# A change to a kernel

A Trainium2 kernel in raw Bass. Each change is traced through the code before it is run; then its result is given, and at the end why.

## The inputs

From the reference program:

~~~python
D_MODEL = 1024
BATCH = 1
SEQ = 256
DEPTH = 2
CTX_LEN = 256
GRID_W = 64
POOL_WIDTH = 512
POOL_WINDOWS = (2, 4, 8, 16)
POOL_GROUPS = len(POOL_WINDOWS)
POOL_GC = POOL_WIDTH // POOL_GROUPS
N_HEADS = 4
HEAD_DIM = 64
V_DIM = 2 * HEAD_DIM
QK_WIDTH = N_HEADS * 2 * HEAD_DIM
ATTN_WIDTH = N_HEADS * V_DIM
MIX_WIDTH = POOL_WIDTH + ATTN_WIDTH
IN_WIDTH = POOL_WIDTH + 2 * QK_WIDTH + ATTN_WIDTH
ROT_AXIS = HEAD_DIM // 2
ROPE_BASE = 10000.0
D_FF = 4 * D_MODEL
Q_BLOCK = 128
N_ADA = 6
EPS = 1e-6
N_EVEN = (DEPTH + 1) // 2
N_ODD = DEPTH // 2
A_HEADS = 8
A_HEAD_DIM = 64
A_WIDTH = A_HEADS * A_HEAD_DIM
MOBA_BLOCK = 256
MOBA_TOPK = 3
Q_CHUNK = 64
ROPE_THETA = 10000.0
B_HEADS = 8
B_HEAD_K = 32
B_HEAD_V = 64
B_KEY_WIDTH = B_HEADS * B_HEAD_K
B_VAL_WIDTH = B_HEADS * B_HEAD_V
GLA_GATE_RANK = 16
GLA_GATE_NORM = 16.0
GLA_CHUNK = 64
MIX_WIDTH_2 = A_WIDTH + B_VAL_WIDTH
EVEN_PROJ = 3 * A_WIDTH + 2 * B_KEY_WIDTH + B_VAL_WIDTH + GLA_GATE_RANK + B_VAL_WIDTH
def setup_inputs(seed=0):
    out = dict(first_inputs(seed))
    for name, value in second_inputs(seed + 1).items():
        if name != "x":
            out[name + "_2"] = value
    return out
def setup_inputs(seed=0):
    import zlib
    import numpy as np
    out = dict(_drawn_inputs(seed))
    spreads = {}
    factors = {'g_mix': 3.302,
     'lam_q2': 2.757,
     'lam_k2': 3.224,
     'g_subln': 4.524,
     'ffn_norm_g_2': 5.909,
     'final_norm_g_2': 22.885,
     'ev_gla_norm_g_2': 3.064,
     'od_b_a_2': 200.0,
     'od_b_x_2': 200.0,
     'od_w_in_2': 26.432,
     'od_conv_w_2': 27.096,
     'od_conv_b_2': 64.0,
     'od_w_a_2': 64.0,
     'od_w_x_2': 64.0,
     'od_lambda_2': 64.0,
     'od_w_out_2': 26.504,
     'ffn_conv_b_2': 3.389}
    for name, (base, spread) in spreads.items():
        noise = np.random.default_rng([zlib.crc32(name.encode()), seed]).standard_normal(out[name].shape)
        drawn = base * np.exp(spread * noise) if base else spread * noise
        out[name] = __import__('jax').numpy.asarray(drawn.astype(out[name].dtype))
    for name, factor in factors.items():
        out[name] = (out[name] * factor).astype(out[name].dtype)
    return out
~~~

## The kernel

This version passes the check below. Parts that the changes do not touch are left out, as marked.

~~~python
import concourse.bass as bass
from concourse import mybir
from contextlib import ExitStack
import math
import numpy as np
F32 = mybir.dt.float32
F32R = mybir.dt.float32r
I32 = mybir.dt.int32
ALU = mybir.AluOpType
ACT = mybir.ActivationFunctionType
AX_X = mybir.AxisListType.X
P = 128
D = 1024
KT = D // P
SEQ = 256
# ... lines 16 to 24 left out
N_OD, N_RG, N_ODOUT = 140, 145, 150
N_GATE = [144, 147, 148, 149]
# ... lines 27 to 34 left out
VEC = {}
V_COLS = 0
# ... lines 37 to 44 left out
    VEC[_name] = V_COLS
# ... lines 46 to 48 left out
class Steps:
    def __init__(self, eng, sem):
        self.eng, self.sem, self.n, self.loop = eng, sem, 0, None
    def step(self, ins):
        ins.then_inc(self.sem, 1)
        self.n += 1
        return ins
    def join(self):
        self.eng.wait_ge(self.sem, self.n if self.loop is None else self.loop[0] * self.loop[1] + self.n)
# ... lines 58 to 64 left out
def build_program(nc, w_stream, w_ada, x_in, vec_in, cst_in, pool_mats, gla_masks, gla_sums, w_pool, w_gk, w_gk2,
                  out):
    ctx = ExitStack()
    with ctx:
# ... lines 69 to 94 left out
        vec = place("vec", [P, V_COLS])
# ... lines 96 to 102 left out
        KB = 1024
# ... lines 104 to 133 left out
        xr = place("xr", [P, KT, SEQ], at=r_base + 8 * KB)
        rg_r = place("rg_r", [P, KT, SEQ], at=r_base + 16 * KB)
        rg_i = place("rg_i", [P, KT, SEQ], at=r_base + 24 * KB)
# ... lines 137 to 162 left out
        rg_t = place("rg_t", [P, KT, SEQ], at=g_base + 24 * KB)
        ps = ctx.enter_context(nc.psum_tensor("ps", [P, 8, 512], F32))
# ... lines 165 to 167 left out
        hi_ready, lo_ready, gemm_done, psum_free = sem("hi_ready"), sem("lo_ready"), sem("gemm_done"), sem("psum_free")
        half_hi, half_lo, half_used = sem("half_hi"), sem("half_lo"), sem("half_used")
# ... lines 170 to 210 left out
        xc0, xc_done, xc_hi, gate_act = (
            sem("xc0"), sem("xc_done"), sem("xc_hi"), sem("gate_act"))
        gg_ready, mean2, rbc_copied = sem("gg_ready"), sem("mean2"), sem("rbc_copied")
        lam_e, lam_c, sig_r, sig_i, rg_exp, rg_s, rg_sqrt, rg_y, rg_yhi, rg_ylo, rg_log = (
            sem("lam_e"), sem("lam_c"), sem("sig_r"), sem("sig_i"), sem("rg_exp"), sem("rg_s"), sem("rg_sqrt"),
            sem("rg_y"), sem("rg_yhi"), sem("rg_ylo"), sem("rg_log"))
        out_ready, stored = sem("out_ready"), sem("stored")
        eps_set = sem("eps_set")
        act_step, dve_step = sem("act_step"), sem("dve_step")
        def V(name, i=0, n=1):
            return vec[:, VEC[name] + i:VEC[name] + i + n]
# ... lines 222 to 226 left out
        def bcl(ap, n):
            return ap.rearrange("p (m o) -> p m o", o=1).broadcast_to([ap.shape[0], ap.shape[1], n])
        S_EPS, S_STD, S_RS, S_MAX, S_Z, S_R, S_NLAM, S_GS = 0, 1, 5, 9, 25, 33, 41, 43
        S_SQRT, S_LE, S_LAMP, S_OSS, S_OSTD, S_ORS = 45, 49, 53, 64, 80, 96
        def sm(c, n=1):
            return small[:, c:c + n]
        S2 = place("small2", [P, 64])
# ... lines 234 to 261 left out
        def _(sp):
# ... lines 263 to 265 left out
            sp.dma_start(vec[:, :], vec_in).then_inc(vec_in_s, 16)
# ... lines 267 to 274 left out
            for n in range(4, 8):
                sp.wait_ge(lo_ready, n - 3)
                sp.dma_start(w_raw[:, n % 4, :], w_stream[n]).then_inc(raw_in[n % 4], 16)
            with sp.Fori(2, N_CHUNKS // 4) as it:
                for r in range(4):
                    sp.wait_ge(lo_ready, it * 4 + (r - 3))
                    sp.dma_start(w_raw[:, r, :], w_stream[bass.ds(it * 4 + r, 1)].rearrange("a p n -> p (a n)"))\
                        .then_inc(raw_in[r], 16)
            for n in range(N_CHUNKS // 4 * 4, N_CHUNKS):
                sp.wait_ge(lo_ready, n - 3)
# ... lines 285 to 290 left out
        def _(pool):
            pool.memset(sm(S_EPS), EPS).then_inc(eps_set, 1)
# ... lines 293 to 317 left out
            pool.wait_ge(psum_free, N_WIN[1])
# ... lines 319 to 326 left out
            pool.wait_ge(psum_free, N_EV)
# ... lines 328 to 338 left out
            for j in range(4):
                t = slice(2 * j, 2 * j + 2)
                pool.wait_ge(x_final, j + 1)
                PT(x[:, t, 0:SEQ], x[:, t, 0:SEQ], bcl(V("g_final", 2 * j, 2), SEQ), ALU.mult).then_inc(x_final, 1)
# ... lines 343 to 353 left out
            for c in range(4):
                pool.wait_ge(xc_hi, c + 1)
                t = slice(2 * c, 2 * c + 2)
                PT(xr_lo[:, t, :], xr[:, t, :], xr_hi[:, t, :].bitcast(F32), ALU.subtract).then_inc(g_ready, 2)
            ffn_products(1)
        @block.tensor
        def _(pe):
# ... lines 361 to 363 left out
            def start_chunk(n, at, free=None):
                pe.wait_ge(half_lo, at(n + 1))
                if isinstance(free, tuple):
                    pe.wait_ge(*free)
                elif n >= 2 and free != 0:
                    pe.wait_ge(psum_free, at(n - 1 if free is None else free))
            def gemm_f(n, hi, lo, cols, ready, at=same, bank=None, free=None, middle=None, late=None):
                start_chunk(n, at, free)
                s = n % 2
                bank = 2 * s if bank is None else bank
                for k in range(KT):
                    if k == KT // 2:
                        pe.wait_ge(lo_ready, at(n + 1))
# ... lines 377 to 390 left out
                last.then_inc(gemm_done, 1)
            def gemm_f_pair(n, hi, lo, cols, ready, at=same, free=(None, None), early=KT - 2,
                            middle=None, after=None):
                def part(n, ks, c=None):
                    s = n % 2
                    for k in ks:
                        if k == KT // 2:
                            pe.wait_ge(lo_ready, at(n + 1))
# ... lines 399 to 416 left out
                for c in range(2):
                    part(n + c, range(early, KT)).then_inc(gemm_done, 1)
            def gemm_1(n, middle, bank, free):
                start_chunk(n, same, free)
                pe.wait_ge(lo_ready, n + 1)
# ... lines 422 to 433 left out
                last.then_inc(gemm_done, 1)
# ... lines 435 to 438 left out
            def gemm_t(n, tiles, ready=None, bank=None, free=None, middle=None):
# ... lines 440 to 443 left out
                bank = 2 * s if bank is None else bank
                for i in range(tiles):
                    o = ps[:, bank + i // 2, (i % 2) * CH:(i % 2 + 1) * CH]
                    t = slice(i * P, (i + 1) * P)
                    for k in range(KT):
                        if i == 0 and k == KT // 2:
                            pe.wait_ge(lo_ready, n + 1)
# ... lines 451 to 457 left out
                last.then_inc(gemm_done, 1)
# ... lines 459 to 596 left out
            def first_tile(k, n):
                pe.wait_ge(h_ready, k + 1)
                if k == 0:
                    pe.wait_ge(half_lo, n + 1)
                if k == KT // 2:
                    pe.wait_ge(lo_ready, n + 1)
# ... lines 603 to 610 left out
                if k == KT - 1:
                    last.then_inc(gemm_done, 1)
# ... lines 613 to 650 left out
            for l in range(2):
                n0 = N_WIN[l]
                hr = (h_ready, H0[f"win{l}"])
                for c in range(8):
                    n = n0 + c
                    bank, free = (2 * (n % 3), n - 2) if l == 0 else (None, None)
# ... lines 657 to 669 left out
                pe.wait_ge(psum_free, n0 + 8)
# ... lines 671 to 833 left out
            def ev_out(c, ks):
                n = N_EVOUT + c
                s = n % 2
                for k in ks:
                    if k == 0:
                        pe.wait_ge(half_lo, n + 1)
                    if k == KT // 2:
                        pe.wait_ge(lo_ready, n + 1)
# ... lines 842 to 849 left out
                    if k == KT - 1:
                        last.then_inc(gemm_done, 1)
# ... lines 852 to 857 left out
            moba("V", 3)
# ... lines 859 to 878 left out
                            gemm_f(n, h_hi, h_lo, slice(0, SEQ), None)
                        elif c == 8:
                            gemm_f_pair(n, g_hi, g_lo, slice(0, SEQ), (g_ready, G0[f"ffn{l}"] + 8 * third))
                        elif c > 9:
                            gemm_f(n, g_hi, g_lo, slice(0, SEQ), None)
            ffn(0)
            for n in range(N_OD, N_RG):
                if n == N_OD:
                    gemm_f(n, h_hi, h_lo, slice(0, SEQ), (h_ready, H0["od"]), **norm_inside(6))
                else:
# ... lines 889 to 899 stand in the diff
                        o = ps[:, 4 * (1 - w) + b, m * SEQ:(m + 1) * SEQ]
                        for kk in range(2):
                            k = 2 * b + kk
                            wh, wl = w_hi[:, s, k, m * P:(m + 1) * P], w_lo[:, s, k, m * P:(m + 1) * P]
                            mm(o, wh, xr_hi[:, k, :], start=(kk == 0), stop=False)
                            mm(o, wh, xr_lo[:, k, :], start=False, stop=False)
                            last = mm(o, wl, xr_hi[:, k, :], start=False, stop=(kk == 1))
# ... lines 907 to 913 stand in the diff
            gemm_f_pair(N_ODOUT, xr_hi, xr_lo, slice(0, SEQ), (rg_ylo, 0), early=KT // 2)
            for c in (2, 3):
                gemm_f(N_ODOUT + c, xr_hi, xr_lo, slice(0, SEQ), None)
            ffn(1)
            norm(8)
        @block.scalar
        def _(act):
            A = nc.scalar.activation
            own = Steps(act, act_step)
            def same(n):
                return n
            def split_hi(n, at=same, it=None, per=0, parts=(0, 1)):
                if n >= N_CHUNKS:
                    return
                w = 16 * (n // 4 + 1)
                for part in parts:
                    if part == 0:
                        act.wait_ge(raw_in[n % 4], w if it is None else it * (per * 4) + w)
                    if n >= 2:
                        act.wait_ge((half_used, gemm_done)[part], at(n - 1))
                    k = slice(part * KT // 2, (part + 1) * KT // 2)
                    A(w_hi[:, n % 2, k, :].rearrange("p k n -> p (k n)"), w_raw[:, n % 4, k.start * CH:k.stop * CH], ACT.Copy)\
                        .then_inc((half_hi, hi_ready)[part], 1)
            def squares(k, j, n=None):
                w = NORMS[k][3]
                if n is not None:
                    act.wait_ge(psum_free, n + 1)
                if j == 3:
                    act.wait_ge(sq_used, 3 * k + 1)
                dst = acc2[:, :, 0:w] if j == 0 else sq[:, j % 2, :, 0:w]
                if NORMS[k][0] == "raw2":
                    for i in range(2):
                        A(dst[:, i, 0:SEQ], x[:, 2 * j + i, 0:SEQ], ACT.Square, scale=V("g_final", 2 * j + i))
                    A(dst[:, :, SEQ:ALLT], x[:, 2 * j:2 * j + 2, 0:SEQ], ACT.Square).then_inc(sq_done, 1)
                    return
                A(dst, x[:, 2 * j:2 * j + 2, 0:w], ACT.Square).then_inc(sq_done, 1)
            def raw_hi(k, j):
                if k == 4 and j == 0:
                    act.wait_ge(gg_ready, 1)
                for t in (2 * j, 2 * j + 1):
                    A(h_hi[:, t, 0:SEQ], x[:, t, 0:SEQ], ACT.Copy, scale=raw_gain(k, t)).then_inc(norm_hi, 1)
            def rstd_copy(k):
                act.wait_ge(rbc_ready, k + 1)
                w = NORMS[k][3]
                A(acc2[:, 0, 0:w], ps[:, 5, 0:w], ACT.Copy).then_inc(rbc_copied, 1)
            def norm_root(k):
                w = NORMS[k][3]
                A(sm(S_SQRT), sm(S_EPS), ACT.Sqrt)
                if NORMS[k][0] == "raw2":
                    act.wait_ge(mean2, 1)
                    A(small[:, S_STD:S_STD + 4], S2[:, S2_M:S2_M + 4], ACT.Sqrt).then_inc(std_ready, 1)
                    return
                act.wait_ge(ss_done, k + 1)
                A(small[:, S_STD:S_STD + w // P], ps[:, 4, 0:w // P], ACT.Sqrt, bias=sm(S_EPS), scale=1.0 / D)\
# ... lines 968 to 996 left out
            def attention(units, u0, q0, l):
                def exponentials(i):
# ... lines 999 to 1002 left out
                    for a in range(2):
                        last = A(prob[:, u % 2, a, 0:w], ps[:, 2 + 2 * (u % 3) + a, 0:w], ACT.Exp,
                                 bias=sm(S_MAX + 2 * (u % 4) + a), scale=0.125, accum_out=sm(S_Z + 2 * (u % 2) + a))
# ... lines 1006 to 1018 left out
                def out_hi(q):
                    act.wait_ge(oT_done, q + 1)
                    qt = units[4 * (q - q0)][0]
                    A(h_hi[:, 4:8, qt * P:(qt + 1) * P], ps[:, 4 + q - q0, :].rearrange("p (h t) -> p h t", h=4), ACT.Copy,
                      scale=small[:, S_GS + l:S_GS + l + 1]).then_inc(ohi_ready, 1)
# ... lines 1024 to 1048 left out
            A(c_win[:, :, C_ZERO:C_ZERO + 2], V("c", 0, 16).rearrange("p (k s) -> p k s", s=2), ACT.Silu).then_inc(c_ready, 1)
            norm_root(0)
            act.wait_ge(lam_sum, 1)
            A(sm(S_LE, 4), ps[:, 0, 0:4], ACT.Exp).then_inc(lam_exp, 1)
            A(S2[:, 0:8], V("lam_od", 0, 8), ACT.Abs).then_inc(lam_e, 1)
            act.wait_ge(lam_e, 1)
            A(S2[:, 0:8], S2[:, 0:8], ACT.Exp, scale=-1.0).then_inc(lam_e, 1)
# ... lines 1056 to 1070 left out
            for l in range(2):
# ... lines 1072 to 1086 left out
                def quarter(it, q):
                    def at(n):
                        return n + per * q if it is None else it * per + n
                    for c in range(8):
# ... lines 1091 to 1099 left out
                        if c < 4:
                            up = 16 * l + 4 * q + c + 1 if it is None else it * 4 + (16 * l + c + 1)
                            act.wait_ge(gemm_done, at(n + 1))
# ... lines 1103 to 1108 left out
                        if it is None and c >= 4:
                            if l:
                                act.wait_ge(psum_free, n + per * q + 1)
# ... lines 1112 to 1145 left out
            def decays(lv):
# ... lines 1147 to 1149 left out
                A(dec[:, lv % 2, :, :].rearrange("p g t -> p (g t)"), ps[:, 6, :], ACT.Exp, scale=1.0 / 16).then_inc(l_dec, 1)
# ... lines 1151 to 1179 left out
            def gla_hi(half):
                act.wait_ge(b_oT, half + 1)
                for i in range(2):
                    last = A(h_hi[:, 2 + 2 * half + i, SEQ:ALLT], ps[:, 4 + half, i * SEQ:(i + 1) * SEQ], ACT.Copy,
                             scale=V("g_gla", 2 * half + i))
                last.then_inc(b_hi, 1)
            for c in range(12):
                n = N_EV + c
                if c == 1:
# ... lines 1189 to 1192 left out
                    A(gl_e[:, :], gl_e[:, :], ACT.Exp, scale=-1.0).then_inc(e_ready, 1)
                    act.wait_ge(e_ready, 2)
                    A(gl_e[:, :], gl_e[:, :], ACT.Ln, bias=1.0).then_inc(l_ready, 1)
# ... lines 1196 to 1203 left out
                if c in EV_ROPE:
                    act.wait_ge(gemm_done, n + 1)
# ... lines 1206 to 1211 left out
                elif c in EV_TOKENS:
                    act.wait_ge(gemm_done, n + 1)
                    dst, c0 = {4: (bv, 0), 5: (bv, 1), 6: (av, 0), 9: (av, 1), 10: (bgate, 0), 11: (bgate, 1)}[c]
                    for t in range(2):
                        last = A(dst[:, t, c0 * CH:(c0 + 1) * CH], ps[:, ev_bank(c), t * CH:(t + 1) * CH],
                                 ACT.Silu if c in EV_GATE else ACT.Copy, scale=sm(S_RS + t))
                    last.then_inc(ev_free[c % 2], 1)
                split_hi(n + 2, parts=(1,))
# ... lines 1220 to 1224 left out
            for c in range(4):
                split_hi(N_EVOUT + c + 2, parts=(0,))
                if c < 3:
                    split_hi(N_EVOUT + c + 2, parts=(1,))
                squares(5, c, N_EVOUT + c)
                raw_hi(5, c)
            def ffn(l):
                k = 5 + 2 * l
                split_hi(N_FFN[l] + 1, parts=(1,))
                norm_root(k)
                for third in range(3):
# ... lines 1236 to 1242 left out
                    for c in range(12):
                        n = N_FFN[l] + 12 * third + c
                        ends = third == 2 and c >= 8
                        split_hi(n + 2, parts=(0,))
                        if c == 0 and third == 0:
                            rstd_copy(k)
# ... lines 1249 to 1252 left out
                        if not (ends and c == 11):
                            split_hi(n + 2, parts=(1,))
                        if c in (2, 4, 6):
                            product_hi(c // 2 - 1)
                        if c < 8:
                            act.wait_ge(psum_free, n + 1)
                            for m in range(2):
                                o = 64 * third + 32 * (c % 2) + 2 * (c // 2) + m
                                last = A(conv_y[:, c % 2, m, :], ffn_s[:, m, :], ACT.Identity, scale=V(f"ffn{l}", o + 16),
                                         bias=V(f"ffn{l}", o + 24))
                            last.then_inc(conv0, 1)
                        if ends:
                            squares(k + 1, c - 8, n)
                            if l == 0:
                                raw_hi(6, c - 8)
# ... lines 1268 to 1313 stand in the diff
            gelu(2, N_GATE[3])
            split_hi(N_GATE[3] + 2, parts=(1,))
            for c in range(4):
                split_hi(N_ODOUT + c + 2, parts=(0,))
                if c < 3:
                    split_hi(N_ODOUT + c + 2, parts=(1,))
                squares(7, c, N_ODOUT + c)
                raw_hi(7, c)
            ffn(1)
            norm_root(8)
        @block.vector
        def _(dve):
            TT, TS, STT, CP = nc.vector.tensor_tensor, nc.vector.tensor_scalar, nc.vector.scalar_tensor_tensor, nc.vector.tensor_copy
# ... lines 1327 to 1329 left out
            def split_lo(n, at=same, parts=(0, 1)):
                if n >= N_CHUNKS:
                    return
                for part in parts:
                    dve.wait_ge((half_hi, hi_ready)[part], at(n + 1))
                    k = slice(part * KT // 2, (part + 1) * KT // 2)
                    TT(w_lo[:, n % 2, k, :].rearrange("p k n -> p (k n)"), w_raw[:, n % 4, k.start * CH:k.stop * CH],
                       w_hi[:, n % 2, k, :].rearrange("p k n -> p (k n)").bitcast(F32), ALU.subtract)\
                        .then_inc((half_lo, lo_ready)[part], 1)
            def add_squares(k, j):
                w = NORMS[k][3]
                dve.wait_ge(sq_done, 4 * k + j + 1)
                if j == 3:
                    TT(sq[:, 1, 0, 0:w], sq[:, 1, 0, 0:w], sq[:, 1, 1, 0:w], ALU.add).then_inc(sq_last, 1)
# ... lines 1344 to 1346 left out
                TT(acc2[:, :, 0:w], acc2[:, :, 0:w], sq[:, j % 2, :, 0:w], ALU.add).then_inc(sq_used, 1)
                if j == 2:
                    dve.wait_ge(sq_used, 3 * k + 2)
                    TT(acc2[:, 0, 0:w], acc2[:, 0, 0:w], acc2[:, 1, 0:w], ALU.add).then_inc(sq_used, 1)
            def norm_diagonal(k):
# ... lines 1352 to 1354 left out
                own.join()
                TT(diag[:, 0:nt, :], bc(ident, nt), bcl(small[:, S_RS:S_RS + nt], P), ALU.mult).then_inc(diag_ready, 1)
            def raw_lo(k, j):
                for t in (2 * j, 2 * j + 1):
                    dve.wait_ge(norm_hi, KT * H_NORM[k] + t + 1)
                    STT(h_lo[:, t, 0:SEQ], x[:, t, 0:SEQ], raw_gain(k, t), h_hi[:, t, 0:SEQ].bitcast(F32), ALU.mult, ALU.subtract)\
# ... lines 1361 to 1366 left out
            def norm_apply(k, rows_at=None, rows_done=None):
                mode, p1, p2, w = NORMS[k]
                dve.wait_ge(rbc_ready, k + 1)
                if mode == "out":
                    for t in range(KT):
                        STT(y_out[:, t, 0:w], x[:, t, 0:w], V(p1, t), ps[:, 5, 0:w], ALU.mult, ALU.mult).then_inc(out_ready, 1)
# ... lines 1373 to 1394 left out
            def ada_rows(done):
                dve.wait_ge(ada_done, done)
                CP(rows[:, :], ps[:, 7, 0:CH]).then_inc(rows_ready, 1)
            def ada_columns(l, group, n, tile0, it=None, part=None):
                dve.wait_ge(col_done, group - 1 if it is None else it + (group - 1))
                dst = ada[:, l, tile0:tile0 + 2 * n, :] if it is None else ada[:, l, bass.ds(it * 2 * n + tile0, 2 * n), :]
                b0 = VEC[f"b_ada{l}"] + tile0
                bias = vec[:, b0:b0 + 2 * n] if it is None else vec[:, bass.ds(it * 2 * n + b0, 2 * n)]
# ... lines 1403 to 1427 left out
            def rope_add(dst, c, tmp, n):
                dve.wait_ge(psum_free, n + 1)
# ... lines 1430 to 1439 left out
            def attention(units, u0, q0, l):
                def maxima(i):
# ... lines 1442 to 1446 left out
                    TS(small[:, c:c + 2], small[:, c:c + 2], -0.125, None, ALU.mult).then_inc(nmax, 1)
# ... lines 1448 to 1466 left out
                def normed(q):
# ... lines 1468 to 1470 left out
                    TT(o_n[:, q % 2, :].rearrange("p (h d) -> p h d", h=4), o_raw[:, q - q0, :].rearrange("p (h d) -> p h d", h=4),
                       bcl(small[:, c:c + 4], P), ALU.mult).then_inc(on_ready, 1)
# ... lines 1473 to 1506 left out
            def gated(n, tile0, l, part, at=same):
                dve.wait_ge(gemm_done, at(n + 1))
# ... lines 1509 to 1514 left out
                last.then_inc(psum_free, 1)
            def added(n, tile0, at=same, freed=1):
                dve.wait_ge(gemm_done, at(n + 1))
                t = slice(tile0, tile0 + 2)
                TT(x[:, t, 0:SEQ], ps[:, 2 * (n % 2):2 * (n % 2) + 2, 0:SEQ], x[:, t, 0:SEQ], ALU.add).then_inc(psum_free, freed)
            dve.wait_ge(sq_done, 2)
            TT(acc2[:, :, :], acc2[:, :, :], sq[:, 1, :, :], ALU.add).then_inc(sq_used, 1)
# ... lines 1522 to 1532 left out
            TT(acc2[:, 0, :], acc2[:, 0, :], acc2[:, 1, :], ALU.add).then_inc(sq_used, 1)
# ... lines 1534 to 1537 left out
            TT(S2[:, S2_GG:S2_GG + KT], V("g_final", 0, KT), V("mix_g0", 0, KT), ALU.mult).then_inc(gg_ready, 1)
# ... lines 1539 to 1553 left out
            def first_raw(t):
# ... lines 1555 to 1557 left out
                for s in range(2):
                    c = slice(s * SEQ, (s + 1) * SEQ)
                    last = STT(h_raw[:, t % 2, c], x[:, t, c], mod[:, 0, 0, t, s:s + 1], ps[:, 5, c], ALU.mult, ALU.mult)
                last.then_inc(norm_raw, 1)
            def first_lo(t):
                dve.wait_ge(norm_hi, t + 1)
                for s in range(2):
                    c = slice(s * SEQ, (s + 1) * SEQ)
                    last = STT(h_lo[:, t, c], h_raw[:, t % 2, c], ada[:, 0, t, s:s + 1], h_hi[:, t, c].bitcast(F32), ALU.add,
# ... lines 1567 to 1572 left out
            split_lo(0, parts=(0,))
            first_lo(0)
            split_lo(1, parts=(0,))
# ... lines 1576 to 1578 left out
            split_lo(0, parts=(1,))
            for group in range(1, 4):
# ... lines 1581 to 1587 left out
                if group == 1:
                    split_lo(1, parts=(1,))
            def lambdas():
                dve.wait_ge(lam_exp, 1)
                for l in range(2):
                    own.step(TT(sm(S_NLAM + l), sm(S_LE + 2 * l + 1), sm(S_LE + 2 * l), ALU.subtract))
                    own.step(TS(sm(S_GS + l), V(f"g_sub{l}"), 1.0 - LAM_INIT[l], None, ALU.mult))
                    own.join()
                    own.step(TS(sm(S_NLAM + l), sm(S_NLAM + l), -LAM_INIT[l], None, ALU.add))
                dve.wait_ge(lam_e, 2)
                e_, s_, q_, p_ = S2[:, 0:8], S2[:, 24:32], S2[:, 32:40], S2[:, 40:48]
                def then(ins):
                    own.step(ins)
                    own.join()
                then(TS(s_, e_, 2.0, None, ALU.add))
                then(nc.vector.reciprocal(s_, s_))
                then(TT(s_, s_, e_, ALU.mult))
                then(TT(q_, s_, s_, ALU.mult))
                then(TS(p_, q_, 1.0 / 17, 1.0 / 15, ALU.mult, ALU.add))
                for k in (13, 11, 9, 7, 5, 3, 1):
                    then(TT(p_, p_, q_, ALU.mult))
                    then(TS(p_, p_, 1.0 / k, None, ALU.add))
# ... lines 1610 to 1616 stand in the diff
                    n = N_WIN[l] + c
                    b = 2 * (n % 3) if l == 0 else 2 * (n % 2)
                    split_lo(n + 2, parts=(0,))
                    dve.wait_ge(gemm_done, n + 1)
                    if c < 4:
                        dst = (qT, kT)[c // 2]
                        rope(dst, c % 2, b, cos, sin, rope_tmp, ALLT if l == 0 or c >= 2 else SEQ).then_inc(psum_free, 1)
                        rope_add(dst, c % 2, rope_tmp, n)
                    else:
                        dst = (v_tok, u_tok)[c // 2 - 2]
                        nt = 4 if l == 0 or c < 6 else 2
                        CP(dst[:, 0:nt, (c % 2) * CH:(c % 2 + 1) * CH],
                           ps[:, b:b + nt // 2, :].rearrange("p b (t n) -> p (b t) n", t=2)).then_inc(psum_free, 1)
                    split_lo(n + 2, parts=(1,))
# ... lines 1631 to 1642 left out
                for c in range(4):
                    n = N_WOUT[l] + c
                    split_lo(n + 2, parts=(0,))
                    gated(n, 2 * c, l, 16)
                    if c < 3:
                        split_lo(n + 2, parts=(1,))
                    if c:
                        add_squares(2 * l + 1, c)
                def mlp_gain():
                    own.step(ada_mod(l, 1))
                    split_lo(N_MLP[l] + 1, parts=(1,))
                    own.join()
# ... lines 1655 to 1663 left out
                def quarter(it, q):
                    def at(n):
                        return n + per * q if it is None else it * per + n
                    for c in range(8):
# ... lines 1668 to 1670 left out
                        if not ends:
                            split_lo(m, at if it is not None else same, (0,))
                        if c < 4:
# ... lines 1674 to 1678 left out
                            TT(relu2[:, :, 0:w], relu[:, c % 2, :, 0:w], relu[:, c % 2, :, 0:w], ALU.mult)\
                                .then_inc(psum_free, 1)
                            dve.wait_ge(psum_free, at(n + 1))
# ... lines 1682 to 1732 left out
            TS(S2[:, S2_M:S2_M + 2], S2[:, S2_M:S2_M + 2], 1.0 / D, EPS, ALU.mult, ALU.add).then_inc(mean2, 1)
# ... lines 1734 to 1737 left out
            def moba(step, u):
# ... lines 1739 to 1753 left out
                elif step == "V":
# ... lines 1755 to 1758 left out
                    TT(a_o[:, u % 2, :].rearrange("p (h d) -> p h d", h=4), ps[:, B + 2, 0:SEQ].rearrange("p (h d) -> p h d", h=4),
                       bcl(small[:, S_R + m4:S_R + m4 + 4], 64), ALU.mult).then_inc(m_o, 1)
# ... lines 1761 to 1778 left out
            def ev_slot(slot):
# ... lines 1780 to 1789 left out
                if slot == PV_SLOT:
                    for t in range(2):
                        dve.wait_ge(b_sqr, t + 1)
                        nc.vector.tensor_reduce(small[:, S_OSS + 8 * t:S_OSS + 8 * t + 8],
                                                b_sq[:, :].rearrange("p (h d) -> p h d", h=8), AX_X, ALU.add).then_inc(b_ssr, 1)
                for step in moba_steps(slot):
                    moba(*step)
                if slot == PV_SLOT + 1:
# ... lines 1798 to 1800 left out
                    for t in range(2):
                        TT(b_o[:, t, :].rearrange("p (h d) -> p h d", h=8), ps[:, 5 + t, :].rearrange("p (h d) -> p h d", h=8),
                           bcl(small[:, S_ORS + 8 * t:S_ORS + 8 * t + 8], 64), ALU.mult).then_inc(b_on, 1)
# ... lines 1804 to 1815 left out
            for c in range(12):
# ... lines 1817 to 1821 left out
                if c == 0:
# ... lines 1823 to 1825 left out
                    dve.wait_ge(gemm_done, n + 1)
                    STT(bq[:, :, :], ps[:, 0:2, 0:SEQ], 32 ** -0.5, bc(rbc, 2), ALU.mult, ALU.mult).then_inc(ev_free[0], 1)
# ... lines 1828 to 1830 left out
                if c == 1:
                    dve.wait_ge(gemm_done, n + 1)
# ... lines 1833 to 1839 left out
                if c in EV_ROPE:
                    dst = (ak, aq)[c % 2] if c < 4 else (ak, aq)[c - 7]
# ... lines 1842 to 1860 left out
            for c in range(4):
                split_lo(N_EVOUT + c + 2, parts=(0,))
                added(N_EVOUT + c, 2 * c, freed=13 if c == 0 else 1)
                if c < 3:
                    split_lo(N_EVOUT + c + 2, parts=(1,))
# ... lines 1866 to 1868 left out
            def ffn(l):
                k = 5 + 2 * l
                split_lo(N_FFN[l] + 1, parts=(1,))
                norm_diagonal(k)
                for third in range(3):
                    pair0, g0 = 12 * l + 4 * third, G0[f"ffn{l}"] + 8 * third
                    for c in range(12):
                        n = N_FFN[l] + 12 * third + c
                        ends = third == 2 and c >= 8
                        split_lo(n + 2, parts=(0,))
                        if c < 8:
# ... lines 1880 to 1883 left out
                            dve.wait_ge(gemm_done, n + 1)
                            TT(ffn_s[:, :, :], ps[:, 2 * (n % 2):2 * (n % 2) + 2, 0:SEQ], bc(rbc, 2), ALU.mult)\
                                .then_inc(psum_free, 1)
                            split_lo(n + 2, parts=(1,))
                            dve.wait_ge(conv0, 24 * l + 8 * third + c + 1)
                            for back in (1, 2):
                                for t in range(2):
                                    o = 64 * third + 32 * (c % 2) + 8 * (2 - back) + 2 * (c // 2) + t
                                    y = conv_y[:, c % 2, t, back:SEQ]
                                    last = STT(y, ffn_s[:, t, 0:SEQ - back], V(f"ffn{l}", o), y, ALU.mult, ALU.add)
                                    if back == 1:
                                        own.step(last)
                                if back == 1:
                                    own.join()
# ... lines 1898 to 1907 left out
                        if not (ends and c == 11):
                            split_lo(n + 2, parts=(1,))
                        if ends:
                            if l == 0:
                                raw_lo(6, c - 8)
                            if c > 8:
                                add_squares(k + 1, c - 8)
            ffn(0)
            split_lo(N_OD + 1, parts=(1,))
            norm_diagonal(6)
# ... lines 1918 to 1931 stand in the diff
                        t = 2 * c + m
                        y = xr[:, t, back:SEQ]
                        last = STT(y, od_s[:, m, 0:SEQ - back], V("od_w", 8 * (3 - back) + t), y, ALU.mult, ALU.add)
                        if back < 3:
                            own.step(last)
# ... lines 1937 to 1948 stand in the diff
                dve.wait_ge(rg_exp, half + 1)
                own.step(TT(rg_r[:, t, :], rg_a[:, t, :], rg_a[:, t, :], ALU.mult))
                own.join()
                STT(rg_t[:, t, :], rg_r[:, t, :], 1.0, rg_t[:, t, :], ALU.add, ALU.mult).then_inc(rg_s, 1)
# ... lines 1953 to 1959 stand in the diff
                    own.step(nc.vector.tensor_tensor_scan(rg_t[:, k, :], rg_a[:, k, :], rg_i[:, k, :], 0.0, ALU.mult, ALU.add))
            def gated_y(i):
                own.join()
                dve.wait_ge(gate_act, i + 1)
                t = RG_TILES[i]
                TT(rg_r[:, t, :], rg_t[:, t, :], gate[:, t, :], ALU.mult).then_inc(rg_y, 1)
            def y_split(i):
                t = RG_TILES[i]
                dve.wait_ge(rg_y, i + 1)
# ... lines 1969 to 2003 stand in the diff
            y_split(1)
            y_split(2)
            split_lo(N_GATE[3] + 2, parts=(1,))
            for c in range(4):
                split_lo(N_ODOUT + c + 2, parts=(0,))
                added(N_ODOUT + c, 2 * c)
                if c < 3:
                    split_lo(N_ODOUT + c + 2, parts=(1,))
                raw_lo(7, c)
                if c:
# ... lines 2014 to 2023 left out
def constants():
# ... lines 2025 to 2043 left out
    for g, w in enumerate((2, 4, 8, 16)):
# ... lines 2045 to 2062 left out
def layout(i):
    a = {k: np.asarray(v) for k, v in i.items()}
    two = {k[:-2]: v for k, v in a.items() if k.endswith("_2")}
    parts = []
# ... lines 2067 to 2113 left out
    vec = np.concatenate(cols, 1)
# ... lines 2115 to 2140 left out
~~~

## The check

Each version is built for the chip and then run in the instruction-level simulator with its race detector on. The run must end, and the outputs must be finite and agree with the reference within bounds. A version can fail by a data race, a semaphore race, a deadlock, NaN or inf, wrong values, a read of memory that it has not written, or a refusal by the build. The simulator fills memory that was never written with NaN and refuses most reads of bytes that still belong to an earlier tile. The race detector takes semaphore waits and drains, with what follows from them, as order. Queue order serves between TensorE's matmuls and transposes, except in the row-tile case below; on another engine it does not order a compute instruction's write after an earlier compute instruction's read, whatever the distance. It also counts as data races, when nothing orders them, two engines on one PSUM bank and 32-partition quadrant, reads included; two matmuls from different row tiles of one tiling mode into one bank and quadrant; and two Pool instructions in which different Q7 cores both read or both write the same 16 partitions, the cores being counted from each operand's start partition. A wait on an engine's compute instruction covers its earlier compute instructions. Most reads of SBUF or PSUM bytes last written under another tensor's name are refused, padding included.

## Change 1, to the kernel above

~~~diff
--- before.py
+++ after.py
@@ -889,11 +889,13 @@
                     gemm_f(n, h_hi, h_lo, slice(0, SEQ), None)
             for w in range(2):
                 n = N_RG + w
-                pe.wait_ge(lo_ready, n + 1)
+                pe.wait_ge(half_lo, n + 1)
                 if w:
                     pe.wait_ge(psum_free, N_RG)
                 s = n % 2
                 for b in range(4):
+                    if b == 2:
+                        pe.wait_ge(lo_ready, n + 1)
                     if w == 0:
                         pe.wait_ge(g_ready, G0["od"] + 2 * b + 2)
                     for m in range(2):
@@ -907,7 +909,7 @@
                     if b == 1:
                         last.then_inc(half_used, 1)
                 last.then_inc(gemm_done, 1)
-            for n, bank, done in zip(N_GATE[1:], (6, 4, 2), ((sig_r, 1), (sig_r, 2), (sig_i, 1))):
+            for n, bank, done in zip(N_GATE[1:], (4, 6, 2), ((sig_r, 1), (sig_r, 2), (sig_i, 2))):
                 pe.wait_ge(*done)
                 gemm_f(n, h_hi, h_lo, slice(0, SEQ), None, bank=bank, free=N_RG)
             pe.wait_ge(sig_i, 2)
@@ -1268,46 +1270,58 @@
             ffn(0)
             split_hi(N_OD + 1, parts=(1,))
             norm_root(6)
+            split_hi(N_OD + 2, parts=(0,))
+            rstd_copy(6)
             for c in range(4):
                 n = N_OD + c
-                split_hi(n + 2, parts=(0,))
-                if c == 0:
-                    rstd_copy(6)
-                split_hi(n + 2, parts=(1,))
                 act.wait_ge(psum_free, n + 1)
                 for m in range(2):
                     t = 2 * c + m
                     last = A(xr[:, t, :], od_s[:, m, :], ACT.Identity, scale=V("od_w", 24 + t), bias=V("od_b", t))
                 last.then_inc(xc0, 1)
+                split_hi(n + 2, parts=(1,))
+                if c == 3:
+                    split_hi(n + 3, parts=(0,))
                 act.wait_ge(xc_done, c + 1)
                 A(xr_hi[:, 2 * c:2 * c + 2, :], xr[:, 2 * c:2 * c + 2, :], ACT.Copy).then_inc(xc_hi, 1)
-            A(sm(S_SQRT), sm(S_EPS), ACT.Sigmoid)
-            split_hi(N_GATE[0] + 2)
-            for w, (dst, name, done) in enumerate(((rg_r, "b_a", sig_r), (rg_i, "b_x", sig_i))):
-                split_hi(N_RG + w + 2, parts=(0,))
-                act.wait_ge(gemm_done, N_RG + w + 1)
-                for half in (1, 0):
-                    for t in range(4 * half, 4 * half + 4):
-                        last = A(dst[:, t, :], ps[:, 4 * (1 - w) + t // 2, (t % 2) * SEQ:(t % 2 + 1) * SEQ], ACT.Sigmoid,
-                                 bias=V(name, t))
-                    last.then_inc(done, 1)
-                split_hi(N_RG + w + 2, parts=(1,))
-            for half in range(2):
+                if c < 3:
+                    split_hi(n + 3, parts=(0,))
+            A(sm(S_SQRT), sm(S_EPS), ACT.Tanh)
+            split_hi(N_GATE[0] + 2, parts=(1,))
+            def half_sigmoid(dst, name, w, half, done):
+                for t in range(4 * half, 4 * half + 4):
+                    last = A(dst[:, t, :], ps[:, 4 * (1 - w) + t // 2, (t % 2) * SEQ:(t % 2 + 1) * SEQ], ACT.Tanh,
+                             bias=V(name, t), scale=0.5)
+                last.then_inc(done, 1)
+            def decay(half):
                 t = slice(4 * half, 4 * half + 4)
                 act.wait_ge(rg_log, half + 1)
                 A(rg_a[:, t, :], rg_r[:, t, :], ACT.Exp, scale=-1.0)
                 A(rg_t[:, t, :], rg_r[:, t, :], ACT.Tanh).then_inc(rg_exp, 1)
-                if half == 0:
-                    split_hi(N_GATE[1] + 2)
+            split_hi(N_RG + 2, parts=(0,))
+            act.wait_ge(lam_c, 1)
+            act.wait_ge(gemm_done, N_RG + 1)
+            half_sigmoid(rg_r, "b_a", 0, 0, sig_r)
+            half_sigmoid(rg_r, "b_a", 0, 1, sig_r)
+            split_hi(N_RG + 2, parts=(1,))
+            decay(0)
+            split_hi(N_RG + 3, parts=(0,))
+            decay(1)
+            act.wait_ge(gemm_done, N_RG + 2)
+            half_sigmoid(rg_i, "b_x", 1, 0, sig_i)
+            half_sigmoid(rg_i, "b_x", 1, 1, sig_i)
+            split_hi(N_RG + 3, parts=(1,))
             for half in range(2):
                 act.wait_ge(rg_s, half + 1)
                 a = rg_t[:, 4 * half:4 * half + 4, :]
                 A(a, a, ACT.Sqrt).then_inc(rg_sqrt, 1)
+            split_hi(N_GATE[1] + 2, parts=(0,))
             def gelu(i, chunk):
                 act.wait_ge(psum_free, chunk + 1)
                 g = gate[:, RG_TILES[i], :]
                 A(g, g, ACT.Gelu_apprx_tanh).then_inc(gate_act, 1)
             gelu(0, N_GATE[1])
+            split_hi(N_GATE[1] + 2, parts=(1,))
             split_hi(N_GATE[2] + 2)
             gelu(1, N_GATE[2])
             split_hi(N_GATE[3] + 2, parts=(0,))
@@ -1610,7 +1624,8 @@
                 then(STT(p_, p_, 2.0, s_, ALU.mult, ALU.mult))
                 then(TS(q_, V("lam_od", 0, 8), -1.0, 0.0, ALU.mult, ALU.max))
                 then(TT(p_, p_, q_, ALU.add))
-                TS(S2[:, 8:16], p_, 8.0, None, ALU.mult).then_inc(lam_c, 1)
+                then(TS(vec[:, VEC["b_a"]:VEC["b_a"] + 16], vec[:, VEC["b_a"]:VEC["b_a"] + 16], 0.5, None, ALU.mult))
+                TS(S2[:, 8:16], p_, 4.0, None, ALU.mult).then_inc(lam_c, 1)
             for l in range(2):
                 cos, sin = C("cos"), C("sin")
                 for c in range(8):
@@ -1918,14 +1933,13 @@
             for c in range(4):
                 n = N_OD + c
                 b = 2 * (n % 2)
-                split_lo(n + 2, parts=(0,))
                 if c == 0:
                     dve.wait_ge(rbc_copied, 3)
                 else:
                     dve.wait_ge(xc_done, c)
                 dve.wait_ge(gemm_done, n + 1)
                 TT(od_s[:, :, :], ps[:, b:b + 2, 0:SEQ], bc(rbc, 2), ALU.mult).then_inc(psum_free, 1)
-                split_lo(n + 2, parts=(1,))
+                split_lo(n + 2, parts=(0,))
                 dve.wait_ge(xc0, c + 1)
                 for back in (1, 2, 3):
                     for m in range(2):
@@ -1937,12 +1951,13 @@
                     if back < 3:
                         own.join()
                 last.then_inc(xc_done, 1)
+                split_lo(n + 2, parts=(1,))
             def copy_gate(j):
                 n = N_GATE[j]
-                if j != 2:
+                if j in (1, 3):
                     split_lo(n + 2, parts=(0,))
                 dve.wait_ge(gemm_done, n + 1)
-                b = (2 * (n % 2), 6, 4, 2)[j]
+                b = (2 * (n % 2), 4, 6, 2)[j]
                 TT(gate[:, 2 * j:2 * j + 2, :], ps[:, b:b + 2, 0:SEQ], bc(rbc, 2), ALU.mult).then_inc(psum_free, 1)
             def decay(half):
                 t = slice(4 * half, 4 * half + 4)
@@ -1953,7 +1968,7 @@
             def recurrence_input(half):
                 t = slice(4 * half, 4 * half + 4)
                 dve.wait_ge(rg_sqrt, half + 1)
-                own.step(TT(rg_i[:, t, :], rg_i[:, t, :], rg_t[:, t, :], ALU.mult))
+                own.step(STT(rg_i[:, t, :], rg_i[:, t, :], 0.5, rg_t[:, t, :], ALU.mult, ALU.mult))
             def recurrence(half):
                 own.join()
                 for k in range(4 * half, 4 * half + 4):
@@ -1969,35 +1984,41 @@
                 CP(xr_hi[:, t, :], rg_r[:, t, :]).then_inc(rg_yhi, 1)
                 dve.wait_ge(rg_yhi, i + 1)
                 TT(xr_lo[:, t, :], rg_r[:, t, :], xr_hi[:, t, :].bitcast(F32), ALU.subtract).then_inc(rg_ylo, t.stop - t.start)
+            def log_decay(half):
+                t = slice(4 * half, 4 * half + 4)
+                dve.wait_ge(sig_r, half + 1)
+                STT(rg_r[:, t, :], rg_r[:, t, :], 1.0, bcl(S2[:, 8 + 4 * half:12 + 4 * half], SEQ), ALU.add, ALU.mult)\
+                    .then_inc(rg_log, 1)
+            def gated_input(half):
+                t = slice(4 * half, 4 * half + 4)
+                dve.wait_ge(sig_i, half + 1)
+                return STT(rg_i[:, t, :], rg_i[:, t, :], 1.0, xr[:, t, :], ALU.add, ALU.mult)
+            dve.wait_ge(xc_done, 4)
             copy_gate(0)
-            split_lo(N_GATE[0] + 2, parts=(1,))
-            split_lo(N_RG + 2)
+            split_lo(N_GATE[0] + 2)
+            split_lo(N_RG + 2, parts=(0,))
+            dve.wait_ge(lam_c, 1)
+            log_decay(0)
+            log_decay(1)
+            split_lo(N_RG + 2, parts=(1,))
+            decay(0)
             split_lo(N_RG + 3, parts=(0,))
-            dve.wait_ge(lam_c, 1)
-            for half in range(2):
-                t = slice(4 * half, 4 * half + 4)
-                dve.wait_ge(sig_r, 2 - half)
-                TT(rg_r[:, t, :], rg_r[:, t, :], bcl(S2[:, 8 + 4 * half:12 + 4 * half], SEQ), ALU.mult).then_inc(rg_log, 1)
-            dve.wait_ge(sig_i, 1)
-            TT(rg_i[:, 4:6, :], rg_i[:, 4:6, :], xr[:, 4:6, :], ALU.mult).then_inc(psum_free, 2)
-            dve.wait_ge(psum_free, N_RG + 2)
-            own.step(TT(rg_i[:, 6:8, :], rg_i[:, 6:8, :], xr[:, 6:8, :], ALU.mult))
-            dve.wait_ge(sig_i, 2)
-            own.step(TT(rg_i[:, 0:4, :], rg_i[:, 0:4, :], xr[:, 0:4, :], ALU.mult))
+            decay(1)
+            own.step(gated_input(0))
+            gated_input(1).then_inc(psum_free, 2)
             split_lo(N_RG + 3, parts=(1,))
-            decay(0)
-            copy_gate(1)
-            split_lo(N_GATE[1] + 2, parts=(1,))
-            decay(1)
+            own.join()
             recurrence_input(0)
             recurrence(0)
+            copy_gate(1)
+            dve.wait_ge(psum_free, N_RG + 2)
+            recurrence_input(1)
+            split_lo(N_GATE[1] + 2, parts=(1,))
+            gated_y(0)
+            y_split(0)
+            recurrence(1)
             copy_gate(2)
-            gated_y(0)
-            recurrence_input(1)
-            y_split(0)
-            split_lo(N_GATE[2] + 2, parts=(0,))
-            recurrence(1)
-            split_lo(N_GATE[2] + 2, parts=(1,))
+            split_lo(N_GATE[2] + 2)
             copy_gate(3)
             gated_y(1)
             gated_y(2)
~~~

### Trace

1. Hunks in order.
- PE RG loop (n=145, 146): the start wait becomes `half_lo`, with `lo_ready` at b==2. Gate chunks 147, 148, 149 use banks 4, 6, 2 behind sig_r 1, sig_r 2, sig_i 2.
- ACT: split_hi parts move inside the od loop; Sigmoid becomes Tanh with scale 0.5; halves run 0, 1; both decays run before the second RG read; weight splits are spread out.
- DVE lambdas: 16 columns from `VEC["b_a"]` are halved in place; the factor 8.0 becomes 4.0.
- DVE od loop: split_lo parts move later.
- copy_gate: banks become 4, 6, 2 and the splits change.
- recurrence_input becomes STT with 0.5.
- DVE tail: `log_decay`, `gated_input` and a new order.

2. PE halves. b=0,1 use k=0..3, the part that `half_lo` n+1 announces; b=2,3 use k=4..7, after `lo_ready` n+1. For w=0 each b still waits g_ready, which Pool raises after xc_hi; xc_hi follows ACT's rstd_copy, the last printed reader of bank 5. For w=1, banks 0..3, `psum_free, N_RG` (145) is copy_gate(0), later on DVE than the TT that read bank 2 for chunk 143. No open bank remains.

3. Gate banks. w=0 results lie in banks 4..7: half 0 reads 4,5 and half 1 reads 6,7. The halves now run 0 then 1, so sig_r 1 frees 4,5 and gate 147 takes bank 4; sig_r 2 frees 6,7 for 148. w=1 lies in 0..3; sig_i 2 follows the reads of 2,3, and gate 149 takes 2. copy_gate's `(…, 4, 6, 2)[j]` matches. ODOUT 150 in bank 0 comes after `pe.wait_ge(sig_i, 2)`; 151 in bank 2 needs psum_free 150, copy_gate(3).

4. Deadlock in the od loop?
- c=0: ACT has done 142p0 (half_used 141) and rstd_copy. DVE needs gemm_done 141, then raises psum_free 141 and does 142p0. ACT gives xc0 1 and 142p1 (gemm_done 141), then waits xc_done 1. DVE's convolution needs only xc0 1; its 142p1 then finds hi_ready 143.
- c=1: ACT did 143p0 at the end of c=0 (half_used 142, from chunk 141, whose halves existed before). DVE's TT needs gemm_done 142 and xc_done 1; 143p0 finds half_hi 144.
- c=3: ACT did 145p0 (half_used 144). After xc0 4 it does 145p1 (gemm_done 144) and 146p0 (half_used 145, chunk 144). Chunk 144 needs lo_ready 145, given by DVE at the end of c=2, and psum_free 143. It runs, and no cycle forms.

5. Deadlock in the tail?
- DVE: copy_gate(0) (gemm_done 145), split_lo 146 (ACT's 146p1 needs gemm_done 145), 147p0. ACT's 147p0 needs half_used 146, from chunk 145 b=1, which needs half_lo 146 and g_ready. Good.
- ACT: gemm_done 146, sig_r 1,2, 147p1, then decay(0) on rg_log 1. DVE: log_decay(0), (1), 147p1, decay(0) on rg_exp 1. Both advance.
- ACT 148p0 needs half_used 147, from chunk 146, fed by split_lo(146). DVE 148p0 follows. ACT decay(1), gemm_done 147, sig_i 1,2, 148p1, then rg_s 1,2, which DVE's two decays raise without needing sig_i.
- DVE: gated inputs, 148p1, recurrence 0, copy_gate(1) with 149p0. ACT's 149p0 follows the Sqrts, needing half_used 148, from chunk 147, which was ready. gemm_done 148 gives psum_free 148; gelu(0) runs, then ACT 149p1, which DVE takes before gated_y(0).
- ACT 150 needs half_used and gemm_done 149; chunk 148 needs lo_ready 149, already given. DVE copy_gate(2) raises psum_free 149, gelu(1) runs, and ACT 151p0 needs half_used 150, from chunk 149 with split 149 complete. copy_gate(3) takes 151p0. The part order is monotone on ACT and DVE: 142p0, 142p1, … 151p0.
- SP loads chunk n at lo_ready n-3: 146 needs 143, and 150 needs 147. Both are met.

6. psum_free counts. copy_gate(0) makes 145, `gated_input(1).then_inc(psum_free, 2)` makes 147, copy_gate(1) 148. Could `dve.wait_ge(psum_free, N_RG + 2)` pass through copy_gate(1) alone? 145+1 is 146, so the +2 must be present. gelu(0) waits 148, which is gate 1 landed.

7. DVE hazards. gated_input(0) is a step, joined before recurrence_input(0). gated_input(1) is covered by the 147 wait. recurrence_input(1) is a step, joined in gated_y(0) and recurrence(1) before rg_t is overwritten. gated_y(0) writes rg_r tiles that DVE's decay read; that decay's rg_s led to ACT's rg_sqrt, already waited. xr is read after `dve.wait_ge(xc_done, 4)`. od_s is rewritten only after xc_done c and the earlier xc0 wait.

8. y_split(0) overwrites xr_hi and xr_lo, which PE reads in chunks 145, 146. copy_gate(1) has already waited gemm_done 148, later in PE's order.

9. ACT now writes rg_a and rg_t before gemm_done 147. Does chunk 146 read those bytes? It reads xr_hi, xr_lo and weights. rg_a's and xr_hi's places are left out, but y_split(0) writes those tensors while rg_a and rg_t of half 1 are still needed, so an overlap there would not suit either order. Older users are behind gemm_done 146 and rg_log.

10. Bias halving. `act.wait_ge(lam_c, 1)` stands before the first `half_sigmoid`; the halving goes through `then`, which joins, and precedes the lam_c instruction. Sixteen columns cover b_a and b_x only if the two are adjacent with eight each; the VEC order is left out. Each is indexed by t in 0..7, so eight apiece fits.

11. Arithmetic. sigmoid(z) = (1+tanh(z/2))/2, and scale 0.5 with the halved bias gives z/2. (1+tanh)·4p = 8·sigmoid·p. (1+tanh)·x·0.5·sqrt = i·x·sqrt. All factors match. 1+tanh loses relative accuracy for very negative z, an absolute error near 6e-8; the square root enlarges it only where the gate is almost shut. Moderate z leaves it small, though the check's bounds are unseen.

12. Legality. STT with an immediate, an SBUF input and a broadcast input is within the operands already used. Tanh and Exp share `exp_and_others` as the Trainium skill's page "ScalarE: Activation LUTs" lists, so the regrouping is meaningful and harmless.

13. Weighing: no certain fault was found. The riskiest new accesses are the in-place halved biases, closed by `act.wait_ge(lam_c, 1)` apart from the unseen adjacency, and gate 147 in bank 4, closed by sig_r 1 after half 0. The remaining risk is wrong values from column order or from cancellation. The forecast is a pass.

Verdict before the run: it passes the check (chance of passing: 86 in 100).

### Result

The version passed the check. It also gave the right result on a Trainium2 chip.

## Why change 1 passed

A near version failed with a data race:

~~~text
RaceCondition: Single-core race (core 0)
WRITE(gate_102) without proper synchronization with prior op READ(od_s_103) which is DVE instruction #1214, but this WRITE is only synchronized with DVE instructions through #1213.
[cut]
~~~

From that version to this one:

~~~diff
--- before.py
+++ after.py
@@ -1994,4 +1994,5 @@
                 dve.wait_ge(sig_i, half + 1)
                 return STT(rg_i[:, t, :], rg_i[:, t, :], 1.0, xr[:, t, :], ALU.add, ALU.mult)
+            dve.wait_ge(xc_done, 4)
             copy_gate(0)
             split_lo(N_GATE[0] + 2)
~~~

The place most easily broken is `copy_gate(0)`. It writes `gate`, and the near version's message pairs that WRITE with a READ of `od_s` by DVE instruction #1214. The two names therefore share bytes, though their placement is not printed. The read is one of the two convolution STTs at c=3, back=3, the second of which carries `last.then_inc(xc_done, 1)`. The own-step joins cover only `back < 3`.

Before the change, `copy_gate(0)` began with `split_lo(n + 2, parts=(0,))`. It waited for half_hi 147, which ACT raised in `split_hi(N_GATE[0] + 2)`, after `act.wait_ge(xc_done, 4)`. That chain ordered the write after the read.

Change 1 cuts the chain. `if j in (1, 3):` drops that split, and ACT now does the first part of chunk 146 before its xc_done wait. The waits that remain do not help. hi_ready 146 in the loop's last split is also raised before ACT waits for xc_done 4. gemm_done 145 comes from chunk 144, which needs no result of the c=3 convolution.

The added `dve.wait_ge(xc_done, 4)` restores the order directly, and it is the only line by which the versions differ. The deciding rule is the check's: queue order on DVE does not order a write after an earlier read, whatever the distance. The near version on a chip: not run.

The trace in hindsight. The forecast was right, but the reasons missed the main risk. Step 7 did quote `dve.wait_ge(xc_done, 4)`, yet used it only for reads of `xr`. It never asked whether `gate` lies over `od_s`, which the message shows. Step 4 and step 5 did the useful work: their semaphore counts hold when recounted, and the run met no deadlock.

Step 9 rested on left-out placements and argued from what "would not suit either order". Step 10 guessed that b_a and b_x are adjacent with eight columns each. Step 3 took chunk 151's bank wait from partly left-out code. The result settles the bounds doubt of step 11, and gives no sign against the guesses of steps 9 and 10.

To carry over. When weight splits are moved or dropped around a write to a reused buffer, list what each removed wait also ordered through the other engine. Then look for a wait covering the last same-engine read of those bytes, under any tensor name.
